# A change to a kernel

A Trainium2 kernel in raw Bass. Each change is traced through the code before it is run; then its result is given, and at the end why.

## The inputs

From the reference program:

~~~python
D_MODEL = 1024
BATCH = 1
SEQ = 256
DEPTH = 1
CHUNK = 64
D_CONV = D_MODEL
CONV_WIDTH = 31
D_SGU = D_MODEL
SGU_BLOCK = 128
SGU_GROUPS = 8
SGU_GROUP_DIM = D_SGU // SGU_GROUPS
D_IN = 2 * D_CONV + 2 * D_SGU + 2 * D_MODEL
SPLITS = (D_CONV, 2 * D_CONV, 2 * D_CONV + 2 * D_SGU, 2 * D_CONV + 2 * D_SGU + D_MODEL)
N_EXPERTS = 32
TOP_K = 4
D_EXPERT = D_MODEL
SWIGLU_LIMIT = 7.0
SWIGLU_ALPHA = 1.702
MOE_BLOCK = 128
LN_EPS = 1e-5
DEEPNORM_ALPHA = float((2 * DEPTH) ** 0.25)
DEEPNORM_BETA = float((8 * DEPTH) ** -0.25)
DEPTH_2 = 2
N_MIXERS = 2
N_POOL_LAYERS = (DEPTH_2 + 1) // 2
N_GDN_LAYERS = DEPTH_2 // 2
PLE_DIM = 256
D_FF = 4 * D_MODEL
POOL_WINDOWS = (2, 4, 8, 16)
N_POOL_GROUPS = len(POOL_WINDOWS)
POOL_GROUP = D_MODEL // N_POOL_GROUPS
GDN_HEADS = 8
GDN_HEAD_DIM = 128
GDN_KEY_DIM = GDN_HEADS * GDN_HEAD_DIM
GDN_VAL_DIM = GDN_HEADS * GDN_HEAD_DIM
GDN_CONV_DIM = 2 * GDN_KEY_DIM + GDN_VAL_DIM
CONV_WIDTH_2 = 4
RMS_EPS = 1e-6
L2_EPS = 1e-6
def setup_inputs(seed=0):
    out = dict(first_inputs(seed))
    for name, value in second_inputs(seed + 1).items():
        if name != "x":
            out[name + "_2"] = value
    return out
def setup_inputs(seed=0):
    import zlib
    import numpy as np
    out = dict(_drawn_inputs(seed))
    spreads = {}
    factors = {'b_mod': 4.473,
     'b_in': 8.0,
     'conv_b': 8.0,
     'ln_a_g': 8.0,
     'ln_a_b': 33.121,
     'b_a': 23.851,
     'ln_v_g': 8.0,
     'ln_v_b': 38.342,
     'b_s': 7.676,
     'b_b': 25.721,
     'b_out': 8.0,
     'b_router': 22.125,
     'b_gu': 8.0,
     'b_dn': 8.0,
     'post2_b': 3.048,
     'pool_b_2': 4.198,
     'gdn_norm_w_2': 25.824,
     'ple_gate_b_2': 8.0}
    for name, (base, spread) in spreads.items():
        noise = np.random.default_rng([zlib.crc32(name.encode()), seed]).standard_normal(out[name].shape)
        drawn = base * np.exp(spread * noise) if base else spread * noise
        out[name] = __import__('jax').numpy.asarray(drawn.astype(out[name].dtype))
    for name, factor in factors.items():
        out[name] = (out[name] * factor).astype(out[name].dtype)
    return out
~~~

## The kernel

This version passes the check below. Parts that the changes do not touch are left out, as marked.

~~~python
from contextlib import ExitStack
import concourse.bass as bass
from concourse import mybir
F32 = mybir.dt.float32
F32R = mybir.dt.float32r
BF16 = mybir.dt.bfloat16
I32 = mybir.dt.int32
ALU = mybir.AluOpType
ACT = mybir.ActivationFunctionType
AX = mybir.AxisListType
P = 128
BANKS = 8
# ... lines 13 to 29 left out
def build(nc, A, out):
    S, D = A["x"].shape[1], A["x"].shape[2]
    NT = S // P
    ND = D // P
# ... lines 34 to 36 left out
    NE = A["w_router"].shape[2]
# ... lines 38 to 46 left out
    GTAPS = A["gdn_conv_2"].shape[1]
# ... lines 48 to 50 left out
    with ctx:
# ... lines 52 to 66 left out
        ident = sb("ident", [P, P])
        ones = sb("ones", [P, P])
        minus_half = sb("minus_half", [P, 8])
        before = sb("before", [P, P])
# ... lines 71 to 80 left out
        modc = sb("modc", [P, 48])
# ... lines 82 to 104 left out
        def feat(i):
            return a(i).rearrange("p (m t) -> p m t", t=S)
# ... lines 107 to 110 left out
        def feat_r(i):
            return area_r[:, i * 2048:(i + 1) * 2048].rearrange("p (m t) -> p m t", t=S)
# ... lines 113 to 245 left out
        def split_unit(eng, i, part):
            raw = ring[:, i % RING2, :, :]
            if part == "high":
                eng.wait_ge(w_full[i % RING2], landed_count(PRE + i))
                eng.wait_ge(w_used, PRE + NU * NE + max(i - SPLITS + 1, 0))
                nc.scalar.activation(unit_high(i), raw, ACT.Copy).then_inc(w_high, 1)
            else:
                eng.wait_ge(w_high, i + 1)
                nc.vector.tensor_tensor(unit_low(i), raw, unit_high(i), ALU.subtract).then_inc(w_split, 1)
# ... lines 255 to 263 left out
        def split_early(eng, i, part):
            n = split_unit_of[i]
            raw = slot_area[slot_of(n)].rearrange("p (k n) -> p k n", n=BANK)
            if part == "high":
# ... lines 268 to 274 left out
                nc.scalar.activation(part_high(i), raw, ACT.Copy).then_inc(early_high, 1)
            else:
                eng.wait_ge(early_high, i + 1)
                nc.vector.tensor_tensor(part_low(i), raw, part_high(i), ALU.subtract).then_inc(early_split, 1)
# ... lines 279 to 356 left out
        used, at = {}, [0] * BANKS
# ... lines 358 to 391 left out
        root_asked, root_given = sem("root_asked"), sem("root_given")
# ... lines 393 to 404 left out
        dve_step = sem("dve_step")
# ... lines 406 to 412 left out
        mod2_ready = sem("mod2_ready")
        xn_ready = sem("xn_ready")
        conv_ready = sem("conv_ready")
        v_ready = sem("v_ready")
        m_ready, m_high, m_low = sem("m_ready"), sem("m_high"), sem("m_low")
        ya_high, ya_low = sem("ya_high"), sem("ya_low")
        bias_high, bias_rest = sem("bias_high"), sem("bias_rest")
# ... lines 420 to 425 left out
        diag_ready = sem("diag_ready")
# ... lines 427 to 475 left out
        QS, WS = slice(0, KCH), slice(KCH, P)
# ... lines 477 to 480 left out
        H = [dict(kb=pads[:, 0], kbg=pads[:, 1], kT=half(6, 0), kbT=half(6, 1), qT=half(7, 0), DT=half(7, 1),
# ... lines 482 to 489 left out
        gate_diag = apad[:, :, :].rearrange("p m t -> p (m t)")[:, 0:2 * D].rearrange("p (h d) -> p h d", d=P)
# ... lines 491 to 505 left out
        bgu_raw = a(3)[0:96, :]
        bgu_split = a(4)[0:96, 1024:2048].bitcast(BF16)
        bgu_tmp = a(4)[0:96, 0:1024].bitcast(BF16)
# ... lines 509 to 640 left out
        def _(pool):
# ... lines 642 to 649 left out
            link(nc.gpsimd.memset(ident[:, :], 0.0))
            masked(ident[:, :], [[-1, P]], 0, 1, ALU.not_equal, 1.0)
# ... lines 652 to 684 left out
            link(nc.gpsimd.memset(expert_hot[:, :], 0.0))
            for r in range(3):
                masked(expert_hot[:, 0:NE], [[-1, NE]], -NE * r, 1, ALU.not_equal, 1.0)
            nc.gpsimd.memset(top8[:, :, :], 0.0).then_inc(consts, 1)
            def bc(dst, v):
                pool.dma_start(dst, v.rearrange("(o n) -> o n", o=1).to_broadcast([P, v.shape[0]]))\
                    .then_inc(bc_in, 16)
            norms = [(A["ln_v_g"][0], A["ln_v_b"][0]), (A["post1_g"][0], A["post1_b"][0]),
                     (A["post2_g"][0], A["post2_b"][0])] + \
                    [(A["ln_gain_2"][i, j], A["ln_bias_2"][i, j]) for i in range(2) for j in range(2)]
            def load_norm(i):
                if i:
                    pool.wait_ge(bc_used, i)
                bc(gain_bc[:, :], norms[i][0])
                bc(bias_bc[:, :], norms[i][1])
            late = [0]
            def load(*pairs):
                for dst, src in pairs:
                    late[0] += 16
                    pool.dma_start(dst, src).then_inc(late_in, 16)
                pool.wait_ge(late_in, late[0])
            pool.wait_ge(w_used, used_at[first_unit["mod2_3"] + 3])
            load_norm(0)
            norm_root()
            load_norm(1)
            norm_root()
            for e in range(4):
                emptied(pool, G("convT", e))
                emptied(pool, G("mix", e))
# ... lines 714 to 719 stand in the diff
            inverse_root(rstd[:, 1:2])
            pool.wait_ge(conv_ready, 1)
            pool.wait_ge(bgu_ready, 1)
            full(pool, G("gates_bc", 3))
            for gi, w in enumerate(WINDOWS):
                near, far = window[:, gi, 0:2, :], window[:, gi, 2, :]
                link(nc.gpsimd.memset(window[:, gi, :, :], 1.0 / w))
                masked(near, [[0, 2], [1, P]], 0, -1, ALU.is_ge, 0.0)
                masked(near, [[0, 2], [-1, P]], w - 1, 1, ALU.is_ge, 0.0)
                masked(far, [[-1, P]], w - 1 - P, 1, ALU.is_ge, 0.0)
                link(nc.gpsimd.tensor_scalar(window[:, gi, 0, 0:w], window[:, gi, 0, 0:w], float(w), None, ALU.mult))
                link(nc.gpsimd.tensor_tensor(window[:, gi, 0, 0:w], window[:, gi, 0, 0:w], inv_pos[:, 0:w], ALU.mult))
                for b in range(2):
                    link(nc.gpsimd.tensor_tensor(window[:, gi, b, :], window[:, gi, b, :], ident[:, :],
                                                 ALU.subtract))
            nc.gpsimd.sem_inc(windows_ready, 1)
            def tile_root(t):
                inverse_root(rstd[:, t:t + 1])
            def unit_low_here(i):
                pool.wait_ge(w_high, i + 1)
                pool.wait_ge(w_split, i)
                nc.gpsimd.tensor_tensor(unit_low(i), ring[:, i % RING2, :, :], unit_high(i), ALU.subtract)\
                    .then_inc(w_split, 1)
            pool.wait_ge(w_used, PRE + NU * (NE - 1))
            pool.dma_start(pool_scale_bc, A["pool_scale_2"][0:1, :].to_broadcast([P, D])).then_inc(pool_loads, 16)
            pool.wait_ge(moe_pe, PE.base + NE // EG * PE.per - (len(PE_MAIN) - 1 - PE_MAIN.index("next_gathered")))
            for dst, src in ((pool_w, A["pool_w_2"][0].rearrange("g (k p) d -> p g k d", p=P)),
                             (pool_b_bc, A["pool_b_2"][0].rearrange("(o g) d -> o (g d)", o=1).to_broadcast([P, D]))):
                pool.dma_start(dst, src).then_inc(pool_loads, 16)
# ... lines 749 to 777 left out
        def _(pe):
# ... lines 779 to 784 left out
            def transposed(g, pieces):
                claim(pe, g)
                for i, (src, c) in enumerate(pieces):
                    k = src.shape[0]
                    ins = mm(bank(g)[0:src.shape[1], c:c + k], src, ident[0:k, 0:k], is_transpose=True,
# ... lines 790 to 859 left out
            def parts_of(xs, *at):
                return tuple(x[(slice(None),) + at] for x in xs)
# ... lines 862 to 865 left out
            def feature_major_parts(unit_parts, gname, xs, gi, x_half=lambda h: None):
                gs = [G(gname, gi), G(gname, gi + 1)]
                for h in range(2):
                    x_half(h)
                    u = unit_parts(h)
                    for q in range(2):
                        if h == 0:
                            claim(pe, gs[q])
                        for m in range(2):
                            c = (2 * q + m) * P
                            for k in range(UK):
                                ins = three(bank(gs[q])[:, m * S:(m + 1) * S],
                                            parts_of(u, k, slice(c, c + P)),
                                            parts_of(xs, UK * h + k, slice(None)),
# ... lines 880 to 886 left out
            def token_major_late(name, gname, lhs, n_slab, bias=None):
                for s in range(n_slab):
                    for h in range(2):
                        u = late_unit(LATE[name] + 2 * s + h)
                        for t in range(NT):
# ... lines 892 to 897 left out
                            for k in range(UK):
                                ins = three(bank(g)[:, :], lhs(UK * h + k, t),
                                            parts_of(u, k, slice(None)),
# ... lines 901 to 906 left out
            xs = (feat_r(X_HIGH), feat_r(X_LOW))
            def x_parts(k, t):
                return parts_of(xs, k, slice(t * P, (t + 1) * P))
            def tokens_of(xT):
                return lambda k, t: xT[:, k, t * P:(t + 1) * P]
            def to_features(gname, src, ready, done):
                for t in range(NT):
                    pe.wait_ge(ready, done + t + 1)
                    for q in range(4):
# ... lines 916 to 918 left out
                        for m in range(2):
                            ins = mm(bank(g)[:, m * S + t * P:m * S + (t + 1) * P],
                                     src[:, t, (2 * q + m) * P:(2 * q + m + 1) * P], ident[:, :],
# ... lines 922 to 937 left out
            for i, r in enumerate(PACK_ROWS):
                ins = mm(bank(g)[:, c:c + r], packs[0:r, i, :], ident[0:r, 0:r], is_transpose=True,
# ... lines 940 to 967 left out
            hT = feat(8)
            h_parts = (feat_r(1), feat_r(2))
# ... lines 970 to 1012 left out
            for q in range(4):
                g = G("mix", q)
                claim(pe, g)
                for m in range(2):
                    gr = 2 * q + m
                    for t in range(NT):
                        ins = mm(bank(g)[:, m * S + t * P:m * S + (t + 1) * P],
                                 vt[:, t, gr * P:(gr + 1) * P], wsT[:, gr, :], start=True, stop=True)
                        settle(ins)
                fills(ins, g)
            feature_major("g_b_1", "g_b", hT, 1, first=1)
            for q in range(4):
                emptied(pe, G("mix", q))
            half_slab("w_b", feat(5), 0, 0)
            pe.wait_ge(conv_ready, 1)
            to_tokens("convT", feat(3))
            half_slab("w_b", feat(5), 0, 1)
            half_slab("w_b", feat(5), 1, 0)
            to_features("yaT", tok(8), xn_ready, NT)
            half_slab("w_b", feat(5), 1, 1)
            ya_parts = (feat_r(8), feat_r(2))
            feature_major_early("w_a", "w_a", ya_parts, 0, lambda h: pe.wait_ge(ya_low, 2 + 2 * h))
            feature_major_early("w_a", "w_a", ya_parts, 2, unit0=2)
            def gate_spread(qs):
                for q in qs:
                    g = G("gates_bc", q)
                    claim(pe, g)
                    for i in range(4):
                        ins = mm(bank(g)[:, i * P:(i + 1) * P], ones[:, :], gate_diag[:, 4 * q + i, :],
# ... lines 1042 to 1048 stand in the diff
                u = early_unit(split_at[first_unit["w_out"] + 2 * c + h])
                if h == 0:
                    claim(pe, g)
                for k in range(UK):
                    ins = three(bank(g)[:, :], parts_of((feat_r(7), feat_r(6)), UK * h + k, slice(t * P, (t + 1) * P)),
                                parts_of(u, k, slice(None)), h == 0 and k == 0, h == 1 and k == UK - 1)
                if h == 1:
                    fills(ins, g)
                if t == NT - 1 and h == 0:
                    ins.then_inc(w_used, 1)
                elif t == NT - 1:
                    owed[0] = True
            for t in range(NT):
                for c in range(C):
                    for h in range(2):
                        pe.wait_ge(m_low, 2 + 2 * h)
                        w_out_part(c, h, t)
            h2T = feat(1)
            pe.wait_ge(rows_in, 48)
            for t in range(NT):
                pe.wait_ge(xn_ready, 2 * NT + t + 1)
                for hf in range(NH):
                    g = G("h2T", NH * t + hf)
                    claim(pe, g)
                    for m in range(4):
                        ins = mm(bank(g)[:, m * P:(m + 1) * P], tok(3)[:, t, (4 * hf + m) * P:(4 * hf + m + 1) * P],
                                 ident[:, :], is_transpose=True, start=True, stop=True)
                        settle(ins)
                    fills(ins, g)
# ... lines 1078 to 1144 left out
            def activation_T(w, i, bk):
                DV.did(pe, w, f"act{i}")
                for j in range(2):
                    pairs = e_act[:, 2 * i * P:2 * (i + 1) * P].rearrange("p (f k) -> p k f", k=2)
                    ins = mm(bk[:, j * P:(j + 1) * P], pairs[:, j, :],
                             ident[:, :], is_transpose=True, start=True, stop=True)
                step(ins, w[2])
            def spread_transposed(w, src):
                DV.did(pe, w, "spread1")
                for t in range(NT):
                    ins = mm(bX[:, t * P:(t + 1) * P], src[:, t, :], ident[:, :], is_transpose=True,
# ... lines 1156 to 1246 left out
            for t in range(NT):
                pe.wait_ge(x_ready, t + 1)
                for gi in range(4):
# ... lines 1250 to 1252 left out
                    for m in range(2):
                        o = bank(g)[:, m * S + t * P:m * S + (t + 1) * P]
                        fs = slice((2 * gi + m) * P, (2 * gi + m + 1) * P)
# ... lines 1256 to 1262 left out
            pooled = feat(8)
# ... lines 1264 to 1303 left out
            def ffn(i):
# ... lines 1305 to 1331 left out
                for kq in range(KQ):
                    pe.wait_ge(hid_ready, 2 * (DFF // BANK * i + kq + 1))
                    for c, t in (((0, 0), (0, 1), (1, 0), (1, 1)) if kq < KQ - 1 else ((0, 0), (1, 0), (0, 1), (1, 1))):
                        u = late_unit(n0 + C * kq + c)
                        g = G(f"w2_{i}", NT * c + t)
                        for k in range(UK):
                            f = UK * kq + k
                            hid = parts_of((feat_r(HID_HIGH[f // 8]), feat_r(HID + f // 8)),
                                           f % 8, slice(t * P, (t + 1) * P))
                            ins = three(bank(g)[:, :], hid, parts_of(u, k, slice(None)),
# ... lines 1342 to 1367 left out
            def z_half(s, h):
                u = late_unit(LATE[f"z{s}"] + h)
                for t in range(NT):
# ... lines 1371 to 1373 left out
                    for k in range(UK):
                        ins = three(bank(g)[:, :], x_parts(UK * h + k, t), parts_of(u, k, slice(None)),
# ... lines 1376 to 1385 left out
            for t in range(NT):
                for k in range(ND):
                    for i in (X_HIGH, X_LOW):
                        ins = mm(bank(g)[:, t * 2 * HEADS:(t + 1) * 2 * HEADS],
                                 feat_r(i)[:, k, t * P:(t + 1) * P].bitcast(F32), w_ba[:, k, :],
# ... lines 1391 to 1399 left out
            def heads(name, fn, qs=(0, 1), at=0, ready=None):
                for q in qs:
# ... lines 1402 to 1411 left out
            def tr(src):
                return lambda bk, i, h: mm(bk[:, i * P:(i + 1) * P], src(h), ident[:, :], is_transpose=True,
# ... lines 1414 to 1459 left out
            def chunks(n):
# ... lines 1461 to 1468 left out
                for c in range(2):
                    r = slice(c * KCH, (c + 1) * KCH)
# ... lines 1471 to 1519 left out
            def out_part(n_unit, t):
# ... lines 1521 to 1525 left out
                for k in range(UK):
                    c = (UK * h + k) * P
                    ins = three(bank(g)[:, :], parts_of(oT, t, slice(c, c + P)), parts_of(u, k, slice(None)),
# ... lines 1529 to 1548 left out
        def _(act):
# ... lines 1550 to 1570 left out
            empties(f(mod_row[:, 0, :], bank(g)[:, :], ACT.Copy), g)
            def pairs(gname, fn, qs=range(4)):
                for q in qs:
# ... lines 1574 to 1579 left out
            for q in (0, 2):
                g = G("hT", q)
                full(act, g)
                for m in (2 * q, 2 * q + 1):
                    ins = f(feat(8)[:, m, :], bank(g)[:, m % 2 * S:(m % 2 + 1) * S], ACT.Identity,
                            bias=modc[:, m:m + 1], scale=sc1p[:, m:m + 1])
                empties(ins, g)
            for q in range(4):
                emptied(act, G("hT", q))
                f(feat_r(1)[:, 2 * q:2 * q + 2, :], feat(8)[:, 2 * q:2 * q + 2, :], ACT.Copy).then_inc(h_high, 1)
            early.below(2)
            def gate_a(m, ps):
                return f(feat(3)[:, m, :], ps, ACT.Sigmoid, bias=col("b_in", ND + m))
            def gelu_u(m, ps):
                return f(feat(5)[:, m, :], ps, ACT.Gelu, bias=col("b_in", 2 * ND + m))
            def sigmoid_a(m, ps):
                return f(feat(6)[:, m, :], ps, ACT.Sigmoid, bias=col("b_in", 4 * ND + m))
            def sigmoid_b(m, ps):
                return f(feat(7)[:, m, :], ps, ACT.Sigmoid, bias=col("b_in", 5 * ND + m))
# ... lines 1599 to 1603 left out
            def modulation_row(r):
# ... lines 1605 to 1607 left out
                empties(f(mod_row[:, r, :], bank(g)[:, :], ACT.Copy), g)
# ... lines 1609 to 1612 left out
            early.below(6)
            modulation_row(0)
            gelu_v(0)
            early.below(8)
            gelu_v(1)
            modulation_row(1)
            early.below(11)
            pairs("u", gelu_u, (0, 1))
            early.below(13)
            pairs("u", gelu_u, (2, 3))
            early.below(15)
            pairs("g_a", sigmoid_a, (0, 1))
            early.below(16)
            pairs("g_a", sigmoid_a, (2, 3))
            pairs("g_b", sigmoid_b, (0, 1))
            early.below(18)
            pairs("g_b", sigmoid_b, (2, 3))
            early.below(20)
            for hf in range(NH):
                for t in range(NT):
                    g = G("convT", NT * hf + t)
                    full(act, g)
                    empties(f(tok(8)[:, t, hf * BANK:(hf + 1) * BANK], bank(g)[:, :], ACT.Copy), g)
            for q in range(4):
                pairs("yaT", lambda m, ps: f(feat(2)[:, m, :], ps, ACT.Silu, bias=col("ln_a_b", m),
                                             scale=col("ln_a_g", m)), (q,))
                emptied(act, G("yaT", q))
                full(act, G("yaT", 3))
                f(feat_r(8)[:, 2 * q:2 * q + 2, :], feat(2)[:, 2 * q:2 * q + 2, :], ACT.Copy).then_inc(ya_high, 1)
# ... lines 1642 to 1664 stand in the diff
                g = G("h2T", NH * t + hf)
                full(act, g)
                for m in range(4):
                    mi = 4 * hf + m
                    ins = f(feat(1)[:, mi, t * P:(t + 1) * P], bank(g)[:, m * P:(m + 1) * P], ACT.Identity,
                            bias=modc[:, 24 + mi:25 + mi], scale=sc2p[:, mi:mi + 1])
                empties(ins, g)
            def tokens_copied(t):
                for hf in range(NH):
                    g = G("h2_tok", NH * t + hf)
                    full(act, g)
                    empties(f(h2_tok[:, t, hf * BANK:(hf + 1) * BANK], bank(g)[:, :], ACT.Copy), g)
            for hf in range(NH):
                scaled_features(0, hf)
            tokens_copied(0)
            act.wait_ge(b_out_used, 1)
            for q in range(2):
                g = G("gates_bc", 2 + q)
                full(act, g)
                empties(f(g2_bc[:, q * BANK:(q + 1) * BANK], bank(g)[:, :], ACT.Copy), g)
            scaled_features(1, 0)
            f(cond[:, 0, 0:1], minus_half[:, 0:1], ACT.Exp)
            act.wait_ge(route_ready, 1)
            for t in range(NT):
                ins = f(R["ex"][:, t, :], R["tmp"][:, t, :], ACT.Exp)
            ins.then_inc(moe_act, 1)
            tokens_copied(1)
            def act_block(w, st, y):
                DV.did(act, w, "gate_min")
                AC.step(f(g_sig, g_min, ACT.Sigmoid, scale=SWIGLU), w[2])
                if isinstance(w[2], int) and w[1] == EG - 1:
                    AC.step(f(xg[0], xg_staged, ACT.Copy), w[2])
                PE.did(act, w, "spread_T")
                AC.step(f(st, banks[4][:, 0:S], ACT.Copy), w[2])
# ... lines 1699 to 1702 left out
                AC.step(f(y, banks[7][:, :], ACT.Copy), w[2])
            f(bgu_parts, bgu_split, ACT.Copy).then_inc(moe_act, 1)
            act.wait_ge(moe_pe, 2)
            f(xg[1], banks[FIRST[1]][:, :].rearrange("p (d s) -> p d s", s=2 * BLK), ACT.Copy).then_inc(moe_act, 1)
# ... lines 1707 to 1710 left out
            def p_columns(i):
                g = G(f"pT_{i}")
                full(act, g)
                empties(f(p_T[i], bank(g)[:, :], ACT.Copy), g)
            def p_products(i):
                for s in range(NH):
                    for t in range(NT):
                        g = G(f"proj_{i}", NT * s + t)
                        full(act, g)
                        empties(f(ple[:, t, s * BANK:(s + 1) * BANK], bank(g)[:, :], ACT.Copy), g)
# ... lines 1721 to 1725 left out
            for q in range(4):
                g = G("pooled", q)
                full(act, g)
                empties(f(feat(8)[:, 2 * q:2 * q + 2, :], bank(g)[:, :].rearrange("p (m t) -> p m t", m=2),
                          ACT.Copy), g)
# ... lines 1731 to 1733 left out
            def copy_high(gname, t):
                for hf in range(NH):
                    g = G(gname, NH * t + hf)
                    full(act, g)
                    f(feat_r(X_HIGH)[:, 4 * hf:4 * hf + 4, t * P:(t + 1) * P],
                      bank(g)[:, :].rearrange("p (m c) -> p m c", c=P), ACT.Copy).then_inc(x_high, 1)
# ... lines 1740 to 1789 left out
            for s in range(6):
# ... lines 1791 to 1793 left out
                for q in range(2):
                    g = G(f"qkv{s}", q)
                    full(act, g)
                    f(cp[:, s % 2, 2 * q:2 * q + 2, 3:3 + S],
                      bank(g)[:, :].rearrange("p (m t) -> p m t", m=2), ACT.Copy)
                    for m in range(2):
                        ins = f(sl[s % 2][:, 2 * q + m, :], bank(g)[:, m * S:(m + 1) * S], ACT.Copy,
                                scale=col("gdn_conv", (GTAPS - 1) * 3 * ND + 4 * s + 2 * q + m))
# ... lines 1802 to 1808 left out
            link(f(s_["abs"], s_["abs"], ACT.Exp, scale=-1.0))
# ... lines 1810 to 1815 left out
            def copy_heads(name, dst):
                for q in range(2):
                    g = G(name, q)
                    full(act, g)
                    empties(f(dst[:, 4 * q:4 * q + 4, :],
                              bank(g)[:, :].rearrange("p (h d) -> p h d", d=P), ACT.Copy), g)
# ... lines 1822 to 1831 left out
            def chunk_copies(n_):
                copy_heads(f"u.{n_}", u_tok)
                for q in range(2):
# ... lines 1835 to 1839 left out
                    empties(f(w_T[:, 4 * q:4 * q + 4, :, :],
                              bank(g)[:, :].rearrange("p (h c d) -> p h c d", c=2, d=KCH), ACT.Copy), g)
                for c in range(2):
                    r = slice(c * KCH, (c + 1) * KCH)
                    first = 2 * n_ + c == 0
                    for q in range(2):
# ... lines 1846 to 1849 left out
                        empties(f(o_tok[r, 4 * q:4 * q + 4, :],
                                  bank(g)[r if first else QS, :].rearrange("p (h d) -> p h d", d=P), ACT.Copy), g)
            def o_high(n_):
                for q in range(2):
                    g = G(f"oT.{n_}", q)
                    full(act, g)
                    f(tok_r(4)[:, n_, q * BANK:(q + 1) * BANK], bank(g)[:, :], ACT.Copy).then_inc(x_high, 1)
# ... lines 1857 to 1900 left out
        def _(dve):
            v = nc.vector
            n = [0]
            def link(ins):
                n[0] += 1
                ins.then_inc(dve_step, 1)
                dve.wait_ge(dve_step, n[0])
# ... lines 1908 to 1914 left out
            def moments():
                for t in range(NT):
                    n[0] += 1
                    v.bn_aggr(mv[:, t, :], stats[:, t, :, :].rearrange("p a b -> p (a b)")).then_inc(dve_step, 1)
                dve.wait_ge(dve_step, n[0])
# ... lines 1920 to 1928 left out
            def normalise(dst, src, ready):
                moments()
                root_there()
                for t in range(NT):
                    v.tensor_scalar(dst[:, t, :], src[:, t, :], mv[:, t, 0:1], rstd[:, t:t + 1],
                                    ALU.subtract, ALU.mult).then_inc(ready, 1)
            norm = [0]
            def layer_norm(x, ready=None, after=lambda t: None):
# ... lines 1937 to 1939 left out
                for t in range(NT):
                    n[0] += 1
                    v.scalar_tensor_tensor(x[:, t, :], x[:, t, :], mv[:, t, 0:1], gain_bc[:, :],
                                           ALU.subtract, ALU.mult).then_inc(dve_step, 1)
                dve.wait_ge(dve_step, n[0])
                root_there()
                for t in range(NT):
                    link(v.scalar_tensor_tensor(x[:, t, :], x[:, t, :], rstd[:, t:t + 1], bias_bc[:, :],
                                                ALU.mult, ALU.add))
                    if ready:
                        tick(ready)
                    after(t)
                tick(bc_used)
            def tick(s, k=1):
                dve.sem_inc(s, k)
            def tile_norm(t, ready):
# ... lines 1956 to 1961 left out
                link(v.scalar_tensor_tensor(x_tok[:, t, :], x_tok[:, t, :], mv[:, t, 0:1], gain_bc[:, :],
                                            ALU.subtract, ALU.mult))
# ... lines 1964 to 1966 left out
                if ready:
                    tick(ready)
                if t == NT - 1:
                    tick(bc_used)
# ... lines 1971 to 1977 left out
            def mod_columns(g, r):
                full(dve, g)
                c = slice(16 * r, 16 * r + 16)
                empties(v.tensor_tensor(modc[:, c].rearrange("p (j i) -> p j i", i=4),
# ... lines 1982 to 1986 left out
            v.tensor_scalar(sc1p[:, :], modc[:, 8:16], 1.0, None, ALU.add).then_inc(mod1_ready, 1)
            dve.wait_ge(mod1_ready, 1)
            early = EarlySplitter(dve, "low")
            for q in (1, 3):
                g = G("hT", q)
                full(dve, g)
                for m in (2 * q, 2 * q + 1):
                    ins = v.tensor_scalar(feat(8)[:, m, :], bank(g)[:, m % 2 * S:(m % 2 + 1) * S], sc1p[:, m:m + 1],
                                          modc[:, m:m + 1], ALU.mult, ALU.add)
# ... lines 1996 to 1998 left out
            for q in range(4):
                dve.wait_ge(h_high, q + 1)
                v.tensor_tensor(feat_r(2)[:, 2 * q:2 * q + 2, :], feat(8)[:, 2 * q:2 * q + 2, :],
                                feat_r(1)[:, 2 * q:2 * q + 2, :], ALU.subtract).then_inc(h_low, 1)
# ... lines 2003 to 2006 left out
            acc = feat(3)
            def value_half(c):
                for q in (2 * c, 2 * c + 1):
                    g = G("a_val", q)
                    full(dve, g)
                    for m in range(2):
                        ins = v.scalar_tensor_tensor(apad[:, 2 * q + m, PADC:PADC + S],
                                                     bank(g)[:, m * S:(m + 1) * S], col("b_in", 2 * q + m),
                                                     feat(3)[:, 2 * q + m, :], ALU.add, ALU.mult)
# ... lines 2016 to 2029 left out
            def mixed(q):
# ... lines 2031 to 2037 left out
                empties(v.tensor_tensor(feat(5)[:, 2 * q:2 * q + 2, :],
                                        bank(g)[:, :].rearrange("p (m t) -> p m t", m=2),
                                        feat(5)[:, 2 * q:2 * q + 2, :], ALU.mult), g)
# ... lines 2041 to 2048 left out
            for h in range(2 * TAPS):
# ... lines 2050 to 2056 left out
                if h == 44:
                    for r in range(2):
                        mod_columns(G("mod2T", r), 1 + r)
                    v.tensor_scalar(sc2p[:, :], modc[:, 32:40], 1.0, None, ALU.add).then_inc(mod2_ready, 1)
                    dve.wait_ge(mod2_ready, 1)
# ... lines 2062 to 2066 left out
                if h == 54:
# ... lines 2068 to 2071 left out
                        mixed(q)
                    tick(areas_free)
            dve.wait_ge(conv_step, TAPS * ND)
            tick(conv_ready)
            def weigh(nm, i, q):
                emptied(dve, G("g_b" if nm == "w_b" else "g_a", q))
                g = G(nm, q)
                full(dve, g)
                for m in range(2):
                    mi = 2 * q + m
                    ins = v.scalar_tensor_tensor(feat(i)[:, mi, :], bank(g)[:, m * S:(m + 1) * S],
                                                 col("b_b" if nm == "w_b" else "b_a", mi), feat(i)[:, mi, :],
                                                 ALU.add, ALU.mult)
                    if m == 0:
                        link(ins)
                empties(ins, g)
            weigh("w_b", 7, 0)
            for q in range(4):
                emptied(dve, G("convT", q))
            all_stats(tok(8))
            normalise(tok(8), tok(8), xn_ready)
            early.below(18)
            weigh("w_b", 7, 1)
            def low_of(dst, src, high, highs, done, q):
                dve.wait_ge(highs, q + 1)
                v.tensor_tensor(dst[:, 2 * q:2 * q + 2, :], src[:, 2 * q:2 * q + 2, :], high[:, 2 * q:2 * q + 2, :],
                                ALU.subtract).then_inc(done, 1)
            weigh("w_b", 7, 2)
            for q in range(4):
# ... lines 2101 to 2136 stand in the diff
            link(v.memset(place[:, :, :], -1.0))
            link(v.memset(turns_of[:, 0:1], 0))
            link(v.memset(turns_of[:, 1:2], 1))
            link(v.memset(turns_of[:, NE:NE + EG + 1], NE))
            link(v.memset(gate_of[:, :, :], 0.0))
            dve.wait_ge(b_out_in, 16)
            for q in range(2):
                emptied(dve, G("gates_bc", q))
            link(v.tensor_tensor(b_out_bc, b_out_bc, g1_bc, ALU.mult))
            for t in range(NT):
                n[0] += 1
                v.scalar_tensor_tensor(x_tok[:, t, :], x_tok[:, t, :], ALPHA1, b_out_bc, ALU.mult, ALU.add)\
                    .then_inc(dve_step, 1)
            dve.wait_ge(dve_step, n[0])
            tick(b_out_used)
            late = Splitter(dve, "low")
            highs = [0]
            def low_part(g, dst, high):
                highs[0] += 1
                dve.wait_ge(x_high, highs[0])
                full(dve, g)
                empties(v.tensor_tensor(dst, bank(g)[:, :].rearrange("p (m t) -> p m t", m=dst.shape[1])
                                        if len(dst.shape) == 3 else bank(g)[:, :], high, ALU.subtract), g)
            def x_low(gname, t):
                for hf in range(NH):
                    ms, ts = slice(4 * hf, 4 * hf + 4), slice(t * P, (t + 1) * P)
                    low_part(G(gname, NH * t + hf), feat_r(X_LOW)[:, ms, ts], feat_r(X_HIGH)[:, ms, ts])
            def residual_half(gname, t, hf, alpha):
                g = G(gname, NT * hf + t)
                full(dve, g)
                xs = x_tok[:, t, hf * BANK:(hf + 1) * BANK]
                empties(v.scalar_tensor_tensor(xs, xs, alpha, bank(g)[:, :], ALU.mult, ALU.add), g)
                emptied(dve, g)
                piece_stats(x_tok, t, hf)
            def residual(gname, t, alpha):
                for hf in range(NH):
                    residual_half(gname, t, hf, alpha)
            gated_y = a(2)
            def gated_residual(t, hf):
                cs, i = slice(hf * BANK, (hf + 1) * BANK), NT * hf + t
                g, y = G("w_out", i), gated_y[:, t * D + hf * BANK:t * D + (hf + 1) * BANK]
                full(dve, g)
                empties(v.tensor_tensor(y, bank(g)[:, :], g1_bc[:, cs], ALU.mult), g)
                emptied(dve, g)
                link(v.tensor_tensor(x_tok[:, t, cs], x_tok[:, t, cs], y, ALU.add))
                piece_stats(x_tok, t, hf)
            def tile_norms(t):
                tile_norm(t, None)
                for hf in range(NH):
                    piece_stats(x_tok, t, hf)
                link(v.bn_aggr(mv[:, t, :], stats[:, t, :, :].rearrange("p a b -> p (a b)")))
# ... lines 2188 to 2193 stand in the diff
                for hf in range(NH):
                    gated_residual(t, hf)
                tile_norms(t)
            g = G("h2T", NH * 1 + 1)
            full(dve, g)
            for m in range(4):
                mi = 4 + m
                ins = v.tensor_scalar(feat(1)[:, mi, P:2 * P], bank(g)[:, m * P:(m + 1) * P], sc2p[:, mi:mi + 1],
                                      modc[:, 24 + mi:25 + mi], ALU.mult, ALU.add)
                if m < 3:
                    link(ins)
            empties(ins, g)
            link(v.memset(y_blk, 0.0))
            link(v.memset(spread_T, 0.0))
            g = G("router")
            full(dve, g)
            dve.wait_ge(rows_in, 48)
            L = R["logits"]
            def per_token(c):
                return c.to_broadcast([P, NT, NE])
            empties(v.tensor_tensor(L, bank(g)[:, 0:NT * NE].rearrange("p (t e) -> p t e", t=NT),
                                    router_bc[:, :].unsqueeze(1).to_broadcast([P, NT, NE]), ALU.add), g)
            emptied(dve, g)
            for t in range(NT):
                n[0] += 1
                v.max(top8[:, t, :], L[:, t, :]).then_inc(dve_step, 1)
            dve.wait_ge(dve_step, n[0])
            link(v.tensor_tensor(R["tmp"], L, per_token(top8[:, :, 0:1]), ALU.subtract))
            tick(route_ready)
# ... lines 2223 to 2226 left out
            for t in range(NT):
                n[0] += 1
                v.tensor_tensor_scan(R["prefix"][:, t, :], R["equal"][:, t, :], R["equal"][:, t, :], 0.0,
                                     ALU.add, ALU.bypass).then_inc(dve_step, 1)
            dve.wait_ge(dve_step, n[0])
# ... lines 2232 to 2234 left out
            tick(route_ready)
# ... lines 2236 to 2240 left out
            tick(route_ready)
# ... lines 2242 to 2266 left out
            def sort_experts():
# ... lines 2268 to 2278 left out
                for first, step_, count, run in PLACES:
# ... lines 2280 to 2283 left out
                    v.tensor_copy(dst, src).then_inc(dve_step, 1)
                dve.wait_ge(dve_step, n[0])
                n[0] += 2
                v.tensor_scalar(turns_of[:, EG:NE], at[:, EG:NE], NE - 1, None, ALU.bitwise_and).then_inc(dve_step, 1)
                v.tensor_scalar(counts[:, EG:NE], at[:, EG:NE], NE.bit_length() - 1, None, ALU.arith_shift_right)\
                    .then_inc(dve_step, 1)
                dve.wait_ge(dve_step, n[0])
                tick(order_ready)
# ... lines 2292 to 2299 left out
            def gated(w):
# ... lines 2301 to 2303 left out
                for i in range(2):
                    cs = slice(i * 256, (i + 1) * 256)
# ... lines 2306 to 2311 left out
            for e in range(EG):
                for t in range(NT):
                    n[0] += 1
                    v.tensor_scalar(slots[:, t, e * BLK:(e + 1) * BLK], slot_row[:, 0, 0, :],
                                    place[:, t, e:e + 1], None, ALU.is_equal).then_inc(dve_step, 1)
            dve.wait_ge(dve_step, n[0])
            tick(moe_dve)
# ... lines 2319 to 2322 left out
            tick(route_ready)
# ... lines 2324 to 2326 left out
            tick(moe_dve)
# ... lines 2328 to 2360 left out
            for t in range(NT):
                for hf in range(NH):
                    g = G("moe", 2 * t + hf)
                    full(dve, g)
                    cs = slice(hf * BANK, (hf + 1) * BANK)
                    empties(v.tensor_tensor(ytmp[:, t, cs], bank(g)[:, :], g2_bc[:, cs], ALU.mult), g)
                for hf in range(NH):
                    cs = slice(hf * BANK, (hf + 1) * BANK)
                    emptied(dve, G("moe", 2 * t + hf))
                    n[0] += 1
                    v.scalar_tensor_tensor(x_tok[:, t, cs], x_tok[:, t, cs], ALPHA1, ytmp[:, t, cs],
                                           ALU.mult, ALU.add).then_inc(dve_step, 1)
                for hf in range(NH):
                    dve.wait_ge(dve_step, n[0])
# ... lines 2375 to 2383 left out
            def ffn(i):
# ... lines 2385 to 2407 left out
                for s in range(NH):
                    for t in range(NT):
                        emptied(dve, G(f"gate_{i}", NT * s + t))
                        emptied(dve, G(f"proj_{i}", NT * s + t))
                        cs = slice(s * BANK, (s + 1) * BANK)
# ... lines 2413 to 2417 left out
                for q in range(NQ):
# ... lines 2419 to 2424 left out
                    c = slice(HID * 2048 + q * BANK, HID * 2048 + (q + 1) * BANK)
                    ch = HID_HIGH[q // 4] * 2048 + q % 4 * BANK
                    link(v.tensor_tensor(area[:, c], area[:, c], area[:, c], ALU.mult))
                    v.tensor_tensor(area_r[:, c], area[:, c], area_r[:, ch:ch + BANK], ALU.subtract)\
# ... lines 2429 to 2449 left out
            for s in range(6):
# ... lines 2451 to 2455 left out
                for j in range(GTAPS - 1):
                    for m in range(4):
# ... lines 2458 to 2460 left out
                        v.scalar_tensor_tensor(dst, src, w, dst, ALU.mult, ALU.add).then_inc(dve_step, 1)
                    dve.wait_ge(dve_step, n[0])
                    if j == 1 and s < 5:
                        late.below(w0 + 2 * s + 5)
                tick(conv4_ready)
# ... lines 2466 to 2477 left out
            def unit_length(x, ss, n_, scale):
                x, ss = by_head(x, n_), s_[ss][:, n_, :]
                root_there()
                if scale != 1.0:
                    link(v.tensor_scalar(ss, ss, scale, None, ALU.mult))
# ... lines 2483 to 2487 left out
            tick(next_ready)
# ... lines 2489 to 2497 left out
            tick(gdn_act)
# ... lines 2499 to 2510 left out
            def decay_columns(n_):
# ... lines 2512 to 2514 left out
                empties(v.tensor_tensor(s_["kd"][:, n_, :], bank(g)[:, HEADS:2 * HEADS], s_["g"][:, n_, :],
                                        ALU.subtract), g)
                emptied(dve, g)
                tick(gdn_act)
                ev[0] += 1
            def add_o(n_, c):
                if 2 * n_ + c == 0:
                    return
                r = slice(c * KCH, (c + 1) * KCH)
# ... lines 2524 to 2535 left out
            def decay_logs(n_, q):
                g = G(f"g_row.{n_}", q)
                for i in range(4):
                    h = 4 * q + i
                    ps, mask, dst = bank(g)[:, i * P:(i + 1) * P], decay_mask[:, :], H[n_]["DT"][:, h]
                    if len(dst.shape) == 3:
                        ps, mask = (t.rearrange("p (c d) -> p c d", c=2) for t in (ps, mask))
                    ins = v.scalar_tensor_tensor(dst, ps, s_["g"][:, n_, h:h + 1], mask, ALU.subtract, ALU.add)
                    if i < 3:
                        n[0] += 1
                        ins.then_inc(dve_step, 1)
                dve.wait_ge(dve_step, n[0])
# ... lines 2548 to 2555 left out
            def decayed(nm, n_):
                DT = H[n_]["DT"]
# ... lines 2558 to 2569 left out
            def first_inverse(n_):
                level_mask(n_, 0)
                link(v.tensor_tensor(H[n_]["XT"], ident[:, :].unsqueeze(1).to_broadcast([P, HEADS, P]), H[n_]["M"],
                                     ALU.subtract))
            def inverse(n_, beside):
                for s in range(1, 6):
                    if s < 5:
# ... lines 2577 to 2579 left out
                        tick(gdn_dve)
                    beside(s)
                    for q in range(2):
                        todo = [(2 * q, X), (2 * q + 1, H[n_]["XT"])] if s < 5 else [(q, H[n_]["XT"])]
                        full(dve, G(f"XX{s}.{n_}", todo[-1][0]))
                        for i, dst in todo:
# ... lines 2586 to 2588 left out
                            empties(v.tensor_tensor(d4, d4, bank(g)[:, :].rearrange("p (h d) -> p h d", d=P),
                                                    ALU.subtract), g)
                            emptied(dve, g)
                tick(gdn_dve)
            def less_state(n_, c):
                r = slice(c * KCH, (c + 1) * KCH)
                for q in range(2):
# ... lines 2596 to 2599 left out
                    v.tensor_tensor(d4, d4, bank(g)[WS, :].rearrange("p (h d) -> p h d", d=P),
                                    ALU.subtract).then_inc(u_ready, 1)
            def next_state(n_, c):
                for q in range(2):
# ... lines 2604 to 2608 left out
                    else:
                        for i in range(4):
# ... lines 2611 to 2615 left out
                            if i < 3:
                                n[0] += 1
                                ins.then_inc(dve_step, 1)
                        dve.wait_ge(dve_step, n[0])
# ... lines 2620 to 2632 left out
            def o_unit(n_, q):
                hs = slice(4 * q, 4 * q + 4)
# ... lines 2635 to 2638 left out
            def o_low(n_):
                for q in range(2):
                    cs = slice(q * BANK, (q + 1) * BANK)
                    low_part(G(f"oT.{n_}", q), tok_r(3)[:, n_, cs], tok_r(4)[:, n_, cs])
            def beside_first(s):
                if s == 1:
                    decayed_q(0)
                    decay_rows(1)
                    tick(next_ready)
                elif s == 2:
                    beta_k(1)
                    tick(next_ready)
                elif s == 3:
# ... lines 2652 to 2654 left out
                    empties(v.tensor_tensor(s_["kd"][:, 1, :], bank(g)[:, HEADS:2 * HEADS], s_["g"][:, 1, :],
                                            ALU.subtract), g)
# ... lines 2657 to 2660 left out
                    tick(gdn_act)
# ... lines 2662 to 2666 left out
            def beside_second(s):
# ... lines 2668 to 2671 left out
                elif s == 3:
# ... lines 2673 to 2675 left out
                    tick(next_ready)
# ... lines 2677 to 2681 left out
            tick(gdn_dve)
            beta_k(0)
            tick(gdn_dve)
# ... lines 2685 to 2694 left out
            tick(gdn_act)
# ... lines 2696 to 2701 left out
            tick(gdn_dve)
            level_mask(0, 1)
            tick(gdn_dve)
# ... lines 2705 to 2718 left out
            tick(gdn_dve)
# ... lines 2720 to 2723 left out
            tick(gdn_dve)
            level_mask(1, 1)
            tick(gdn_dve)
# ... lines 2727 to 2731 left out
            tick(gdn_dve)
# ... lines 2733 to 2736 left out
            tick(gdn_dve)
# ... lines 2738 to 2746 left out
            for q in range(2):
                o_unit(1, q)
                tick(gdn_dve)
# ... lines 2750 to 2773 left out
~~~

## The check

Each version is built for the chip and then run in the instruction-level simulator with its race detector on. The run must end, and the outputs must be finite and agree with the reference within bounds. A version can fail by a data race, a semaphore race, a deadlock, NaN or inf, wrong values, a read of memory that it has not written, or a refusal by the build. The simulator fills memory that was never written with NaN and refuses most reads of bytes that still belong to an earlier tile.

## Change 1, to the kernel above

~~~diff
--- before.py
+++ after.py
@@ -714,6 +714,13 @@
             load(*[(bgu_raw[NE * r:NE * (r + 1), :], A["b_gu"][0]) for r in range(3)],
                  (b_dn_sb, A["b_dn"][0]))
             pool.dma_start(b_out_bc, A["b_out"][0:1, :].to_broadcast([P, D])).then_inc(b_out_in, 16)
+            pool.wait_ge(bias_high, 1)
+            nc.gpsimd.tensor_tensor(bgu_raw, bgu_raw, bgu_split, ALU.subtract).then_inc(bias_rest, 1)
+            third = slice(2 * NE, 3 * NE)
+            pool.wait_ge(bias_high, 2)
+            nc.gpsimd.tensor_tensor(bgu_raw[third, :], bgu_raw[third, :], bgu_tmp[third, :], ALU.subtract)\
+                .then_inc(bias_rest, 1)
+            pool.wait_ge(bias_rest, 2)
             for t in (0, 0, 1):
                 inverse_root(rstd[:, t:t + 1])
             load_norm(2)
@@ -1042,7 +1049,7 @@
                                  start=True, stop=True)
                         settle(ins)
                     fills(ins, g)
-            pe.wait_ge(diag_ready, 1)
+            pe.wait_ge(diag_ready, 2 * ND)
             gate_spread((0, 1))
             def w_out_part(c, h, t):
                 g = G("w_out", NT * c + t)
@@ -1642,23 +1649,29 @@
             early.below(22)
             act.wait_ge(late_in, 64)
             f(bgu_split, bgu_raw, ACT.Copy).then_inc(bias_high, 1)
-            act.wait_ge(bias_rest, 1)
-            f(bgu_split[NE:2 * NE, :], bgu_raw[NE:2 * NE, :], ACT.Copy)
-            f(bgu_tmp[2 * NE:3 * NE, :], bgu_raw[2 * NE:3 * NE, :], ACT.Copy).then_inc(bias_high, 1)
-            def m_parts(qs):
-                for q in qs:
-                    act.wait_ge(m_ready, q + 1)
-                    f(feat_r(7)[:, 2 * q:2 * q + 2, :], feat(6)[:, 2 * q:2 * q + 2, :], ACT.Copy).then_inc(m_high, 1)
+            act.wait_ge(conv_ready, 1)
+            act.wait_ge(mod2_ready, 1)
+            for m in range(2 * ND):
+                c = 16 + m if m < ND else 32 + m
+                f(gate_diag[:, m, :], ident[:, :], ACT.Identity, scale=modc[:, c:c + 1]).then_inc(diag_ready, 1)
+            def m_part(q):
+                act.wait_ge(m_ready, q + 1)
+                f(feat_r(7)[:, 2 * q:2 * q + 2, :], feat(6)[:, 2 * q:2 * q + 2, :], ACT.Copy).then_inc(m_high, 1)
+            m_part(0)
+            m_part(1)
             early.below(23)
-            m_parts((0, 1))
+            m_part(2)
             early.below(24)
-            act.wait_ge(bias_rest, 2)
-            f(bgu_split[2 * NE:3 * NE, :], bgu_raw[2 * NE:3 * NE, :], ACT.Copy).then_inc(bias_high, 1)
-            m_parts((2, 3))
+            m_part(3)
             for q in range(2):
                 g = G("gates_bc", q)
                 full(act, g)
                 empties(f(g1_bc[:, q * BANK:(q + 1) * BANK], bank(g)[:, :], ACT.Copy), g)
+            act.wait_ge(bias_rest, 1)
+            f(bgu_split[NE:2 * NE, :], bgu_raw[NE:2 * NE, :], ACT.Copy)
+            f(bgu_tmp[2 * NE:3 * NE, :], bgu_raw[2 * NE:3 * NE, :], ACT.Copy).then_inc(bias_high, 1)
+            act.wait_ge(bias_rest, 2)
+            f(bgu_split[2 * NE:3 * NE, :], bgu_raw[2 * NE:3 * NE, :], ACT.Copy).then_inc(bias_high, 1)
             act.wait_ge(mod2_ready, 1)
             act.wait_ge(bgu_ready, 1)
             def scaled_features(t, hf):
@@ -2101,36 +2114,25 @@
                 low_of(feat_r(2), feat(2), feat_r(8), ya_high, ya_low, q)
             early.below(20)
             weigh("w_b", 7, 3)
-            for m in range(2 * ND):
-                c = 16 + m if m < ND else 32 + m
-                n[0] += 1
-                v.tensor_scalar(gate_diag[:, m, :], ident[:, :], modc[:, c:c + 1], None, ALU.mult)\
-                    .then_inc(dve_step, 1)
-            dve.wait_ge(dve_step, n[0])
-            tick(diag_ready)
             early.below(22)
-            dve.wait_ge(bias_high, 1)
-            v.tensor_tensor(bgu_raw, bgu_raw, bgu_split, ALU.subtract).then_inc(bias_rest, 1)
             def mixture(q):
                 weigh("w_a", 6, q)
                 emptied(dve, G("w_a", q))
                 emptied(dve, G("w_b", q))
                 v.tensor_tensor(feat(6)[:, 2 * q:2 * q + 2, :], feat(6)[:, 2 * q:2 * q + 2, :],
                                 feat(7)[:, 2 * q:2 * q + 2, :], ALU.add).then_inc(m_ready, 1)
-            for q in range(2):
-                mixture(q)
-            dve.wait_ge(bias_high, 2)
-            ps = slice(2 * NE, 3 * NE)
-            v.tensor_tensor(bgu_raw[ps, :], bgu_raw[ps, :], bgu_tmp[ps, :], ALU.subtract).then_inc(bias_rest, 1)
+            def mixture_low(q):
+                low_of(feat_r(6), feat(6), feat_r(7), m_high, m_low, q)
+            mixture(0)
+            mixture(1)
+            mixture_low(0)
+            mixture_low(1)
             early.below(23)
-            for q in range(2):
-                low_of(feat_r(6), feat(6), feat_r(7), m_high, m_low, q)
+            mixture(2)
+            mixture_low(2)
+            mixture(3)
+            mixture_low(3)
             early.below(24)
-            for q in range(2, 4):
-                mixture(q)
-            for q in range(2, 4):
-                low_of(feat_r(6), feat(6), feat_r(7), m_high, m_low, q)
-            dve.wait_ge(bias_high, 3)
             dve.wait_ge(consts, 2)
             link(v.reciprocal(inv_pos[:, :], inv_pos[:, :]))
             tick(bgu_ready)
@@ -2188,6 +2190,8 @@
                 link(v.tensor_scalar(rstd[:, t:t + 1], mv[:, t, 1:2], EPS, None, ALU.add))
                 dve.sem_inc(root_asked, 1)
                 root_there()
+                if t == 0:
+                    dve.wait_ge(bias_high, 3)
                 v.tensor_scalar(tok(3)[:, t, :], x_tok[:, t, :], mv[:, t, 0:1], rstd[:, t:t + 1],
                                 ALU.subtract, ALU.mult).then_inc(xn_ready, 1)
             for t in range(NT):
~~~

### Trace

1. Hunks in order.
 - Pool, after the `b_out_bc` DMA: two `tensor_tensor` on `bgu_raw` (area 3, partitions 0:96), with `bgu_split` and `bgu_tmp` (area 4). Semaphores `bias_high`, `bias_rest`.
 - PE: `diag_ready` threshold 1 becomes `2 * ND` = 16.
 - ACT: writes the 16 blocks of `gate_diag` (over `apad`) and increments `diag_ready` 16 times. `m_part` is per q around `early.below(23)` and `(24)`. The second and third bias copies move behind the `g1_bc` copies.
 - DVE: loses the `gate_diag` block, both bias subtractions, and `wait_ge(bias_high, 3)` before `bgu_ready`. Mixtures and low parts are reordered.
 - DVE `tile_norms`: `wait_ge(bias_high, 3)` at t = 0 before the write of `tok(3)`.

2. Bias handshake, with NE = 32. Pool's four loads end at `late_in` = 64, and `pool.wait_ge(late_in, late[0])` covers them. ACT waits 64, copies to `bgu_split`, `bias_high` = 1. Pool subtracts over 0:96, `bias_rest` = 1. ACT copies 32:64 to `bgu_split` and 64:96 to `bgu_tmp`, `bias_high` = 2. Pool subtracts over 64:96, `bias_rest` = 2. ACT copies 64:96, `bias_high` = 3. Each semaphore has one incrementing engine, and every increment follows a wait on the other side. Does Pool's second subtraction race the uncounted copy of 32:64? That copy touches other partitions. The rewrite of `bgu_split[64:96]` follows `bias_rest` 1, so the first subtraction's read is over.

3. Operand legality. Both tensors are in SBUF, 2048 elements wide (1024 fp32 columns bitcast to bf16), starting at partition 0 or 64. Of memory spaces, the Trainium skill's GPSIMD page bars only PSUM, and it says that the ordinary elementwise path computes in fp32. Its warning about reading partitions that another core wrote does not bite: the same partitions are used, and `bias_high` 2 stands between the two instructions.

4. PE's threshold. `for m in range(2 * ND)` gives m = 0..15, one increment each, so 16. At m = 0 c = 16; m = 7 c = 23; m = 8 c = 40; m = 15 c = 47: inside `modc` [P, 48] and equal to the removed formula. PE reads only after all 16.

5. Who wrote `modc` before ACT reads it? `mod_columns` writes columns 16:32 for r = 1 and 32:48 for r = 2, one `tensor_tensor` each. The `sc2p` instruction reads 32:40 and increments `mod2_ready`. The wait between a column write and `sc2p` would sit in the omitted tail of `mod_columns`. `sc2p` needs that wait on its own account, and the same function serves r = 1. ACT has `act.wait_ge(mod2_ready, 1)` first. `ident` has been read by PE long before and is a Pool constant; ACT's link to it runs through the same waits.

6. Can ACT overwrite `apad` while the convolution reads it? DVE does `dve.wait_ge(conv_step, TAPS * ND)` and then `tick(conv_ready)`; ACT waits `conv_ready` 1 before the first block. The blocks take 16 × 128 = 2048 columns, the same extent as before. `activation` with `Identity` and a [P, 1] scale is used already for `feat(8)`; the product with 1 or 0 is exact.

7. Per-q mixing. q = 0: DVE `mixture(0)` writes `feat(6)` columns 0:2, `m_ready` 1. ACT copies them into `feat_r(7)` columns 0:2, whose old contents were read by the completed addition; `m_high` 1. `low_of` waits `highs, q + 1` = 1, then overwrites `feat_r(6)` columns 0:2, which ACT has finished reading; `m_low` 1. q = 2 uses 4:6 with counts 3; q = 3 uses 6:8 with counts 4. PE waits 2, then 4, and h = 0 uses k 0..3, which is q 0 and 1. These match.

8. Does the new order around the early splits close a cycle? DVE order: mix 0, mix 1, low 0, low 1, below(23), mix 2, low 2, mix 3, low 3, below(24). ACT order: diag, part 0, part 1, below(23), part 2, below(24), part 3. DVE's low 0 and 1 need ACT parts 0 and 1, which need only mix 0 and 1. DVE below(23) needs ACT below(23), which follows part 1. Part 2 needs mix 2. Low 2 needs part 2. Low 3 needs part 3, behind ACT below(24), which is behind part 2 only.

9. Could mix 2 need early unit 23, which DVE formerly split before it? `w_out` takes four early units through `split_at`; the highest bound printed is `below(24)`, so if they are the last they are 20..23 and `w_a` lies at 19 or below, done by `early.below(20)`. Could ACT's high part 23 wait on a slot that PE frees only in `w_out`? PE frees a `w_out` unit only at t = NT - 1, after all four were used at t = 0, so such a wait would hang in any order. Release by `w_a` is reachable, since ACT and DVE do not hold PE there. The waits in `split_early` are partly left out; the printed lines show no cycle.

10. Does Pool's new blocking hold up a root? The second `norm_root()` precedes the block. The next request comes from `tile_norms(0)`. Pool reaches `inverse_root` after `bias_rest` 2, needing ACT past the `g1_bc` copies. Those need PE's `gate_spread((0, 1))`, which needs `diag_ready` 16 and free banks, and `m_part(3)`, which needs mix 3. All of these precede DVE's `tile_norms(0)`. DVE's `wait_ge(bias_high, 3)` comes after its second root; Pool has passed `bias_rest` 2 and ACT's last copy needs nothing more. `b_out_in` is started before the block. No cycle.

11. What did `bias_high` 3 before `bgu_ready` protect? The first printed reuse of area 3 is `tok(3)[:, t, :]`, now behind `dve.wait_ge(bias_high, 3)` at t = 0; t = 1 follows on the same queue. `gated_y` is area 2. ACT's own `f(bgu_parts, bgu_split, ...)` comes after `route_ready`, ticked by DVE after that wait. Pool's windows come after the third `inverse_root`, whose request DVE makes for t = 1, after `bias_high` 3. DVE's memsets of `place`, `turns_of`, `gate_of` and ACT's `g1_bc` write now come before `bias_high` 3. Their addresses are left out, and so is any other waiter of `bgu_ready`; no printed line puts them in areas 3 or 4.

12. PE formerly learned DVE's progress from the `diag_ready` tick. Its later reads of areas 6 and 7 are covered by `m_low`, and PSUM reuse by `claim`; the printed reads need nothing else from it.

13. Weighing: every count matches, and no cycle or unordered pair shows. The riskiest new access is DVE's write of `tok(3)` over `bgu_raw`, closed by `dve.wait_ge(bias_high, 3)`; next is ACT's write over `apad`, closed by `conv_ready`. Residual risk is a race on an omitted alias of area 4 or an omitted use of `bgu_ready`. The forecast is a pass.

Verdict before the run: it passes the check (chance of passing: 77 in 100).

### Result

The version passed the check.

## Why change 1 passed

A near version failed with a data race:

~~~text
RaceCondition: Serialization hazard (Pool instruction with Q7 core 0 reading SBUF partitions 64-79 then Pool instruction with Q7 core 4 reading SBUF partitions 64-79): the earlier instruction is Pool instruction #61 and engine Pool is only synchronized with Pool instructions through #60 when the current instruction issues; two Q7 cores both reading, or both writing, the same 16 SBUF partitions at the same time can corrupt data and hang the Pool engine (seen on trn2 hardware). Make the Pool engine wait for the earlier instruction's completion before it issues the current one.
Earlier instruction:
[cut]
~~~

From that version to this one:

~~~diff
--- before.py
+++ after.py
@@ -721,4 +721,5 @@
             nc.gpsimd.tensor_tensor(bgu_raw[third, :], bgu_raw[third, :], bgu_tmp[third, :], ALU.subtract)\
                 .then_inc(bias_rest, 1)
+            pool.wait_ge(bias_rest, 2)
             for t in (0, 0, 1):
                 inverse_root(rstd[:, t:t + 1])
~~~

The tightest place is on Pool. `bgu_raw[third, :]` starts at partition 64 (`2 * NE`), and the message counts Q7 cores from the operand's start, so core 0 serves partitions 64-79. An instruction over all partitions from 0 serves 64-79 with core 4. The message's rule is that two cores must not both read, or both write, the same 16 partitions at once; the Trainium skill adds that consecutive Pool instructions are no barrier between cores.

There are two such neighbours. The 0:96 subtraction before it is ordered by `pool.wait_ge(bias_high, 2)`, which ACT raises only after `bias_rest` 1, Pool's own completion. After it, `pool.wait_ge(bias_rest, 2)` makes Pool wait for the second subtraction before `inverse_root(rstd[:, t:t + 1])`.

The near version lacks only that line. Its message has core 0 reading 64-79 in #61, then core 4 reading 64-79, with Pool synchronized only through #60. #61 is the `third` subtraction, since the one added line waits for exactly its completion and removes the fault; the later one is likely the first instruction of `inverse_root`, whose body is left out. DVE's root requests give no order: `dve.wait_ge(bias_high, 3)` stands after the second root at t = 0. Before the change both subtractions ran on DVE, so no Q7 cores were involved.

The trace in hindsight. The forecast was right, but step 13's "riskiest new access" is not the tight one. Step 3 is false in "the same partitions are used" as a reason that the core warning "does not bite": partitions 64-79 belong to core 4 in the 0:96 subtraction and to core 0 in the `third` one. Only its second reason, `bias_high` 2, holds. No step asked what follows the second subtraction on Pool; step 10 treated `bias_rest` 2 only as blocking. Step 9 rested on left-out waits and a guess at unit numbers, and steps 5, 11 and 12 on left-out tails, addresses and readers. The pass settles the doubts on deadlock and on aliases in the simulator; it settles nothing about the chip.

To carry over. When work with operands starting at a nonzero partition moves to Pool, count Q7 cores from each operand's start and check that a wait for completion or an explicit drain on Pool stands between it and every Pool instruction, before or after it, in which a different core also reads, or also writes, the same 16 partitions.
